# A change to a kernel

A Trainium2 kernel in Tile. Each change is traced through the code before it is run; then its result is given, and at the end why.

## The inputs

From the reference program:

~~~python
D_MODEL = 1024
BATCH = 1
SEQ = 512
DEPTH = 1
N_MEM = 256
EPS = 1e-6
MLSTM_HEADS = 4
MLSTM_HEAD_DIM = D_MODEL // MLSTM_HEADS
MLSTM_DIM = MLSTM_HEADS * MLSTM_HEAD_DIM
MLSTM_CHUNK = 128
CONV_WIDTH = 4
SGU_GROUPS = 8
SGU_GROUP_DIM = D_MODEL // SGU_GROUPS
SGU_DIM = SGU_GROUPS * SGU_GROUP_DIM
SGU_CHUNK = 128
N_BRANCH = 2
IN_WIDTHS = (2 * MLSTM_DIM, MLSTM_DIM, MLSTM_DIM, MLSTM_HEADS, MLSTM_HEADS, SGU_DIM, SGU_DIM, N_BRANCH * D_MODEL)
IN_DIM = sum(IN_WIDTHS)
SPLIT_POINTS = tuple(int(s) for s in np.cumsum(IN_WIDTHS)[:-1])
XATTN_HEADS = 4
XATTN_HEAD_DIM = D_MODEL // XATTN_HEADS
XATTN_DIM = XATTN_HEADS * XATTN_HEAD_DIM
MOE_GROUPS = 4
EXPERTS_PER_GROUP = 8
N_EXPERTS = MOE_GROUPS * EXPERTS_PER_GROUP
MOE_TOPK = 2
EXPERT_FF = D_MODEL // 2
MOE_BLOCK = 128
kernel_name = 'hybrid_mlstm_sgu_xattn_hmoe'
~~~

The reference program's inputs, by name, type and shape:

~~~text
x: float32 [1, 512, 1024]
mem: float32 [1, 256, 1024]
norm_mix_g: float32 [1, 1024]
w_in: float32 [1, 1024, 8200]
b_gate: float32 [1, 2048]
b_if: float32 [1, 8]
conv_w: float32 [1, 4, 2048]
conv_b: float32 [1, 2048]
mh_norm_g: float32 [1, 1024]
sgu_norm_g: float32 [1, 1024]
w_s: float32 [1, 8, 128, 128]
b_s: float32 [1, 8, 128]
w_out: float32 [1, 1024, 1024]
norm_x_g: float32 [1, 1024]
norm_mem_g: float32 [1, 1024]
w_xq: float32 [1, 1024, 1024]
w_xkv: float32 [1, 1024, 2048]
w_xo: float32 [1, 1024, 1024]
norm_moe_g: float32 [1, 1024]
w_rg: float32 [1, 1024, 4]
b_rg: float32 [1, 4]
w_re: float32 [1, 1024, 32]
b_re: float32 [1, 32]
w1: float32 [1, 32, 1024, 512]
w3: float32 [1, 32, 1024, 512]
w2: float32 [1, 32, 512, 1024]
norm_f_g: float32 [1024]
~~~

## The kernel

This version passes the check below. Parts that the changes do not touch are left out, as marked.

~~~python
from collections import deque
from contextlib import ExitStack
import numpy as np
import concourse.bass as bass
import concourse.tile as tile
from concourse import mybir
from concourse._compat import with_exitstack
import concourse._compat as _compat
def _warn_once_fixed(msg, *args, **kwargs):
    pass
_compat.warn_once_per_call_stack = _warn_once_fixed
_compat.log.warn_once_per_call_stack = _warn_once_fixed
try:
    import concourse.bass as _b
    _b.log.warn_once_per_call_stack = _warn_once_fixed
except Exception:
    pass
F32 = mybir.dt.float32
F32R = mybir.dt.float32r
BF = mybir.dt.bfloat16
I32 = mybir.dt.int32
AF = mybir.ActivationFunctionType
OP = mybir.AluOpType
AX = mybir.AxisListType
P = 128
D = 1024
S = 512
T = S // P
NMEM = 256
TM = NMEM // P
H = 4
DH = 256
EPS = 1e-6
NE = 32
FF = 512
CAP = 64
BIG = 1e30
SLOT = 2048
NSLOT = 18
LATE = 15
NAMES = {}
@with_exitstack
def trunk(ctx: ExitStack, tc: tile.TileContext, a: dict, out: bass.AP, dbg=None):
    nc = tc.nc
    PE, DV, AC, PO = nc.tensor, nc.vector, nc.scalar, nc.gpsimd
    cst = ctx.enter_context(tc.tile_pool(name="cst", bufs=1))
    big = ctx.enter_context(tc.tile_pool(name="big", bufs=1))
    psp = ctx.enter_context(tc.tile_pool(name="psp", bufs=1, space=bass.MemoryType.PSUM))
    ctx.enter_context(tc.manual_schedule())
    def dump(name, ap):
        if dbg is not None and name in dbg:
            nc.sync.dma_start(dbg[name], ap)
    def view(pool, shape, dt, name, tag, bufs, width):
        free = shape[1:]
        NAMES.setdefault(tag, set()).add(name)
        n = int(np.prod(free))
        t = pool.tile([P, n], dt, name=name, tag=tag, bufs=bufs, padded_shape=[P, width])[0:shape[0]]
        if len(free) == 2:
            t = t.rearrange("p (a b) -> p a b", b=free[1])
        elif len(free) == 3:
            t = t.rearrange("p (a b c) -> p a b c", b=free[1], c=free[2])
        return t
    def slot(shape, dt=F32, name="m8"):
        return view(big, shape, dt, name, "m8", NSLOT, SLOT * (2 if dt == BF else 1))
    def k4(shape, dt=F32, name="k4"):
        return view(big, shape, dt, name, "k4", 5, 1028)
    def k2(shape, dt=F32, name="k2"):
        return view(big, shape, dt, name, "k2", 9, (S + 3) * (2 if dt == BF else 1))
    def sm(shape, dt=F32, name="sm"):
        return view(big, shape, dt, name, "sm", 24, 16)
    def md(shape, dt=F32, name="md"):
        return view(big, shape, dt, name, "md", 5, 128)
    def bank(shape, dt=F32, name="ps"):
        return view(psp, shape, dt, name, "ps", 8, 512)
    def rows(w, r0, n, c0, nc_):
        return w[r0:r0 + n, c0:c0 + nc_].rearrange("(k p) c -> p k c", p=P)
    w_in, w_out, w_xq, w_xkv, w_xo = (a[n][0] for n in ("w_in", "w_out", "w_xq", "w_xkv", "w_xo"))
    x_sb = cst.tile([P, T, D], F32, name="x_sb")
    xr = a["x"][0].rearrange("(t p) d -> p t d", p=P)
    def load_x(t):
        nc.sync.dma_start(x_sb[:, t], xr[:, t])
    load_x(0)
    def bcast(v, n, tl):
        nc.gpsimd.dma_start(tl, bass.AP(tensor=v.tensor, offset=v.offset, ap=[[0, P], [1, n]]))
    def gain(name, src, eng=None):
        g = k4([P, D], name=name)
        (eng or nc.gpsimd).dma_start(g, bass.AP(tensor=src.tensor, offset=src.offset, ap=[[0, P], [1, D]]))
        return g
    g_mix = gain("g_mix", a["norm_mix_g"], nc.scalar)
    ident = cst.tile([P, P], F32, name="ident")
    PO.memset(ident, 0.0)
    PO.affine_select(ident, ident, pattern=[[-1, P]], base=0, channel_multiplier=1,
                     compare_op=OP.not_equal, fill=1.0)
    mhalf = cst.tile([P, 16], F32, name="mhalf")
    PO.memset(mhalf, -0.5)
    class Stream:
        def __init__(self, items):
            self.items, self.raw, self.cut = items, {}, {}
        def load(self, i):
            if i < len(self.items) and i not in self.raw:
                w, r0, c0 = self.items[i]
                t = slot([P, 4, 512], name="raw")
                nc.sync.dma_start(t, rows(w, r0, 512, c0, 512))
                self.raw[i] = t
        def split(self, i):
            if i < len(self.items) and i not in self.cut:
                self.load(i)
                raw = self.raw[i]
                hi = slot([P, 4, 512], F32R, name="whi")
                lo = slot([P, 4, 512], F32R, name="wlo")
                for q in range(2):
                    s = slice(2 * q, 2 * q + 2)
                    AC.copy(hi[:, s], raw[:, s])
                    DV.tensor_sub(lo[:, s], raw[:, s], hi[:, s].bitcast(F32))
                self.cut[i] = (hi, lo)
        def at(self, i):
            self.split(i)
            return self.cut[i]
        def ahead(self, i):
            self.split(i + 1)
            self.load(i + 2)
            self.load(i + 3)
    Q0, V0, O0, I0, U0, SV0, G0 = 0, 2048, 3072, 4096, 4104, 5128, 6152
    order = []
    def blk(w, c0):
        order.extend([(w, 0, c0), (w, 512, c0)])
    for hb in range(2):
        c = hb * 512
        for c0 in (V0, Q0, Q0 + 1024, O0, G0):
            blk(w_in, c0 + c)
    for c0 in (SV0, SV0 + 512):
        blk(w_in, c0)
    for hb in range(2):
        blk(w_in, U0 + hb * 512)
# ... lines 135 to 145 left out
    ws = Stream(order)
    pos = [0]
    def nxt():
        r = ws.at(pos[0])
        pos[0] += 1
        return r
    def ahead():
        ws.ahead(pos[0] - 1)
    side = deque()
    def pump(n=1):
        while n > 0 and side:
            try:
                next(side[0])
                n -= 1
            except StopIteration:
                side.popleft()
    def drain():
        pump(10 ** 6)
    def rstd_of(ssq, n, width, r=None):
        m = sm([P, n], name="ms")
        DV.tensor_scalar(m, ssq, 1.0 / width, EPS, op0=OP.mult, op1=OP.add)
        if r is None:
            r = sm([P, n], name="rs")
        PO.tensor_tensor(r, m, mhalf[:, :n], op=OP.pow)
        return r
    def norm_tok(src, g, dst):
        ssq = sm([P, 1], name="ssq")
        AC.activation(dst, src, AF.Square, accum_out=ssq)
        r = rstd_of(ssq, 1, D)
        DV.scalar_tensor_tensor(dst, src, r, g, op0=OP.mult, op1=OP.mult)
    def transposed(src, hi, lo, t):
        ps = bank([P, 4, P], name="pT")
        for k in range(4):
            PE.transpose(ps[:, k], src[:, k * P:(k + 1) * P], ident)
        ts = slice(t * P, (t + 1) * P)
        AC.copy(hi[:, :, ts], ps)
        DV.tensor_sub(lo[:, :, ts], ps, hi[:, :, ts].bitcast(F32))
    def xparts(n=S):
        return ([slot([P, 4, n], F32R, name=f"xh{i}") for i in range(2)],
                [slot([P, 4, n], F32R, name=f"xl{i}") for i in range(2)])
    def turn(xs, parts, t):
        for i in range(2):
            transposed(xs[:, i * 512:(i + 1) * 512], parts[0][i], parts[1][i], t)
    def norms(n, src, g, parts):
        xs = {}
        for t in range(n + 2):
            if t >= 2:
                turn(xs.pop(t - 2), parts, t - 2)
            if t < n:
                xs[t] = k4([P, D], name="xs")
                norm_tok(src(t), g, xs[t])
            yield
    def three(ps, lh, ll, rh, rl, first, last):
        PE.matmul(ps, lh, rh, start=first, stop=False)
        PE.matmul(ps, ll, rh, start=False, stop=False)
        PE.matmul(ps, lh, rl, start=False, stop=last)
    def tok_unit(ps, parts, kh, w, t, first, last, mid=None):
        hi, lo = w
        ts = slice(t * P, (t + 1) * P)
        for k in range(4):
            if k == 2 and mid:
                mid(t)
            three(ps, parts[0][kh][:, k, ts], parts[1][kh][:, k, ts], hi[:, k], lo[:, k],
                  first and k == 0, last and k == 3)
# ... lines 210 to 224 left out
    def block_T(parts, evac, pumps=1, n=S):
        ps = {}
        for kh in range(2):
            hi, lo = nxt()
            ahead()
            for m in range(4):
# ... lines 231 to 233 left out
                for k in range(4):
                    first, last = kh == 0 and k == 0, kh == 1 and k == 3
                    xh, xl = parts[0][kh][:, k], parts[1][kh][:, k]
                    PE.matmul(ps[m], hi[:, k, ms], xh, start=first, stop=False)
                    PE.matmul(ps[m], hi[:, k, ms], xl, start=False, stop=False)
                    PE.matmul(ps[m], lo[:, k, ms], xh, start=False, stop=last)
                if kh == 1:
                    evac(m, ps[m])
                pump(pumps)
    ws.load(0)
    load_x(1)
    ws.load(1)
    load_x(2)
    load_x(3)
    xn = xparts()
    x0 = {}
    def norm0(t):
        x0[t] = k4([P, D], name="xs")
        norm_tok(x_sb[:, t], g_mix, x0[t])
    vrow = md([96, P], name="vrow")
    nc.sync.dma_start(vrow[0:64], a["conv_w"][0].rearrange("j (c p) -> (j c) p", p=P))
    nc.sync.dma_start(vrow[64:80], a["conv_b"][0].rearrange("(c p) -> c p", p=P))
    nc.sync.dma_start(vrow[80:88], a["b_s"][0])
    nc.sync.dma_start(vrow[88:96], a["norm_moe_g"][0].rearrange("(c p) -> c p", p=P))
    vec = cst.tile([P, 96], F32, name="vec")
    wif = cst.tile([P, 8, 8], F32, name="wif")
    nc.sync.dma_start(wif, w_in[:, I0:I0 + 8].rearrange("(k p) c -> p k c", p=P))
    bif = cst.tile([64, 1], F32, name="bif")
    b_if = a["b_if"]
    nc.sync.dma_start(bif[0:4], b_if[0, 0:4].rearrange("(h o) -> h o", o=1))
    nc.sync.dma_start(bif[32:36], b_if[0, 4:8].rearrange("(h o) -> h o", o=1))
    norm0(0)
    turn(x0[0], xn, 0)
    ws.split(0)
    norm0(1)
    maskbig = md([P, P], name="maskbig")
    PO.memset(maskbig, 0.0)
    PO.affine_select(maskbig, maskbig, pattern=[[1, P]], base=0, channel_multiplier=-1,
                     compare_op=OP.is_ge, fill=BIG)
    sel_ = k2([4, 4, P], name="sel_")
    PO.memset(sel_, 1.0)
    PO.affine_select(sel_, sel_, pattern=[[-1, 4], [0, P]], base=0, channel_multiplier=1,
                     compare_op=OP.is_equal, fill=0.0)
    sel = k2([4, 4, P], F32R, name="sel")
    ones_r = md([4, P], name="ones_r")
    PO.memset(ones_r, 1.0)
    def pre0(t):
        if t + 2 < T:
            norm0(t + 2)
        if t + 1 < T:
            turn(x0[t + 1], xn, t + 1)
    vt = {}
    qk = {}
    og = {}
    ya = {}
    g_mh = None
    def v_block(hb):
        for hh in range(2):
            vt[2 * hb + hh] = k4([P, T, DH + 1], name="v")
            PO.memset(vt[2 * hb + hh][:, :, DH:DH + 1], 1.0)
        def evac(t, ps):
            for hh in range(2):
                AC.copy(vt[2 * hb + hh][:, t, 0:DH], ps[:, hh * DH:(hh + 1) * DH])
        block_tok(xn, evac, pre=pre0 if hb == 0 else None)
    def qk_block(hb, which):
        dst = slot([P, 4, S], name="qk")
        qk[which, hb] = dst
        def evac(m, ps):
            cb = which * 8 + hb * 4 + m
            xp = k2([P, S + 3], name="xp")
            PO.memset(xp[:, 0:3], 0.0)
            AC.copy(xp[:, 3:], ps)
            acc = k2([P, S], name="cacc")
            AC.activation(acc, ps, AF.Identity, bias=vec[:, 64 + cb:65 + cb],
# ... lines 308 to 313 left out
        def silu(m):
            if m >= 0:
                AC.activation(dst[:, m], accs[m], AF.Silu)
# ... lines 317 to 319 left out
    def if_block():
# ... lines 321 to 341 left out
        AC.activation(e, e, AF.Exp, scale=-1.0)
        AC.activation(e, e, AF.Ln, bias=1.0)
        DV.scalar_tensor_tensor(f, f, 0.0, e, op0=OP.min, op1=OP.subtract)
        yield
        lf = k2([4, S], name="glf")
        AC.copy(lf, f)
        b = k2([4, S], name="gb")
        for j in range(T):
            js = slice(j * P, (j + 1) * P)
            DV.tensor_tensor_scan(b[:, js], ones_r, lf[:, js], 0.0, op0=OP.mult, op1=OP.add)
        ap = gi
        DV.tensor_sub(ap, ap, b)
        mx = k2([4, S], name="mx")
        mt = lf
        for j in range(T):
            js = slice(j * P, (j + 1) * P)
            ini = 0.0 if j == 0 else mt[:, j * P - 1:j * P]
            DV.tensor_tensor_scan(mx[:, js], ap[:, js], ap[:, js], ini, op0=OP.max, op1=OP.max)
            DV.tensor_add(mt[:, js], b[:, js], mx[:, js])
        yield
        off = k4([4, 6, P], name="off")
        n = 0
        srcs = {}
        for i in range(T):
            cur = ap[:, i * P:(i + 1) * P]
            srcs[i, i] = cur
            for j in range(i + 1, T):
                DV.tensor_scalar(off[:, n], cur, b[:, j * P - 1:j * P], None, op0=OP.add)
                cur = off[:, n]
                srcs[i, j] = cur
                n += 1
        yield
        yield
        pc = bank([P, 14, 4], name="pcol")
        for n, kk in enumerate(sorted(srcs)):
            PE.transpose(pc[:, n], srcs[kk], ident[0:4, 0:4])
        for j in range(T):
            PE.transpose(pc[:, 10 + j], mt[:, j * P:(j + 1) * P], ident[0:4, 0:4])
        cols = cst.tile([P, 14, 4], F32, name="cols")
        AC.copy(cols[:, 0:10], pc[:, 0:10])
        AC.activation(cols[:, 10:14], pc[:, 10:14], AF.Exp, scale=-1.0)
        idx = {kk: n for n, kk in enumerate(sorted(srcs))}
        AC.copy(sel, sel_)
        mxh, mxl = k2([4, S], F32R, name="mxh"), k2([4, S], F32R, name="mxl")
        AC.copy(mxh, mx)
        DV.tensor_sub(mxl, mx, mxh.bitcast(F32))
        gates["g"] = (mxh, mxl, cols, idx)
    gates = {}
    def mlstm(hb):
        mxh, mxl, cols, idx = gates["g"]
        hns = slot([P, T, 512], name="ya")
        ya[hb] = hns
        yield
        for hh in range(2):
            h = 2 * hb + hh
            q, k = qk[0, hb], qk[1, hb]
            mb = bank([P, S], name="mb")
            PE.matmul(mb, sel[:, h], mxh, start=True, stop=False)
            PE.matmul(mb, sel[:, h], mxl, start=False, stop=True)
            st = {}
            for i in range(T):
                n = (T - i) * P
                ps = bank([P, S], name="sc")[:, 0:n]
                for c in range(2):
                    PE.matmul(ps, k[:, 2 * hh + c, i * P:(i + 1) * P], q[:, 2 * hh + c, i * P:],
                              start=c == 0, stop=c == 1)
                de = k2([P, S], name="de")
                dg = md([P, P], name="dg")
                DV.tensor_tensor(dg, mb[:, i * P:(i + 1) * P], maskbig, op=OP.add)
                for j in range(i, T):
                    AC.activation(de[:, (j - i) * P:(j - i + 1) * P],
                                  dg if j == i else mb[:, j * P:(j + 1) * P], AF.Exp, scale=-1.0,
                                  bias=cols[:, idx[i, j], h:h + 1])
                st[i] = k2([P, n], name="st")
                DV.scalar_tensor_tensor(st[i], ps, DH ** -0.5, de[:, 0:n], op0=OP.mult, op1=OP.mult)
                yield
            for j in range(T):
                ps = bank([P, S], name="pv")
                for i in range(j + 1):
                    PE.matmul(ps[:, 0:DH + 1], st[i][:, (j - i) * P:(j - i + 1) * P],
                              vt[h][:, i], start=i == 0, stop=i == j)
                nd = sm([P, 1], name="nd")
                DV.tensor_scalar(nd, ps[:, DH:DH + 1], -1.0, cols[:, 10 + j, h:h + 1], op0=OP.mult, op1=OP.max)
                DV.tensor_tensor(nd, ps[:, DH:DH + 1], nd, op=OP.max)
# ... lines 426 to 436 left out
    def o_block(hb):
        og[hb] = slot([P, T, 512], name="og")
        def evac(t, ps):
            AC.activation(og[hb][:, t], ps, AF.Sigmoid)
        block_tok(xn, evac)
    def gate_evac(c0, use):
        bg = k2([P, 512], name="bg")
        bcast(a["b_gate"][0, c0:c0 + 512], 512, bg)
        def evac(t, ps):
            z = k2([P, 512], name="gz")
            DV.tensor_tensor(z, ps, bg, op=OP.add)
            AC.activation(z, z, AF.Sigmoid)
            use(t, z)
        return evac
    def gated(hb):
        for t in range(T):
            DV.tensor_mul(ya[hb][:, t], ya[hb][:, t], og[hb][:, t])
            yield
# ... lines 455 to 458 left out
        PO.affine_select(wsn, wsn, pattern=[[0, 8], [-1, P]], base=0, channel_multiplier=1,
                         compare_op=OP.is_ge, fill=0.0)
        sgw["t"] = slot([P, 8, P], name="wsT")
        for _ in range(4):
# ... lines 463 to 484 left out
        def use(t, z, hb=hb):
            DV.tensor_mul(og[hb][:, t], og[hb][:, t], z)
# ... lines 487 to 491 left out
    svq = cst.tile([P, 2, T], F32, name="svq")
    def sv_block(hb):
        sv[hb] = slot([P, T, 512], name="sv")
        def evac(t, ps):
            AC.activation(sv[hb][:, t], ps, AF.Gelu_apprx_tanh)
            sq = k2([P, 512], name="sq")
            AC.activation(sq, sv[hb][:, t], AF.Square, accum_out=svq[:, hb, t:t + 1])
        block_tok(xn, evac)
# ... lines 500 to 510 left out
    def u_block(hb):
        ub[hb] = slot([P, T, 512], name="ub")
        def evac(t, ps):
            AC.activation(ub[hb][:, t], ps, AF.Gelu_apprx_tanh)
        block_tok(xn, evac)
    def mix(hb):
        for gl in range(4):
            g = hb * 4 + gl
            gs = slice(gl * P, (gl + 1) * P)
            ps = bank([P, T, P], name="mixp")
            PE.matmul(ps, sgw["t"][:, g], sv[hb][:, :, gs], start=True, stop=True)
            DV.scalar_tensor_tensor(ub[hb][:, :, gs], ps, vec[:, 80 + g:81 + g], ub[hb][:, :, gs],
                                    op0=OP.add, op1=OP.mult)
            yield
    yT = ([], [])
    def turn_y(hb):
        for i in range(2):
            yT[i].append(slot([P, 4, S], F32R, name=f"y{'hl'[i]}"))
        for t in range(T):
            transposed(ya[hb][:, t], yT[0][hb], yT[1][hb], t)
            yield
# ... lines 532 to 536 left out
        def use(t, z, hb=hb):
            DV.tensor_mul(z, z, ub[hb][:, t])
            DV.tensor_add(ya[hb][:, t], ya[hb][:, t], z)
        block_tok(xn, gate_evac(D + hb * 512, use))
        drain()
    def half_tok(parts, kh, c, pumps=1):
        w = nxt()
        ahead()
        for t in range(T):
            ps = bank([P, 512], name="acc")
            tok_unit(ps, parts, kh, w, t, True, True)
            xs = x_sb[:, t, c * 512:(c + 1) * 512]
            DV.tensor_add(xs, xs, ps)
            pump(pumps)
# ... lines 551 to 555 left out
    def mem_src(t):
        return mem_sb[t]
# ... lines 558 to 570 left out
    wt = {}
    def half_load(w, r0, nr, name):
        k = nr // P
        t = slot([P, k, 2048 // k], name=name)
        nc.sync.dma_start(t, w(r0, nr))
        return t
    def block_loads(tag, e):
        def of(w):
            if isinstance(e, int):
                return lambda r0, n: w[e, r0:r0 + n].rearrange("(k p) c -> p k c", p=P)
            return lambda r0, n: w[bass.ds(e, 1), r0:r0 + n].rearrange("o (k p) c -> p (o k) c", p=P)
        r = []
        for kh in range(2):
            for n, w in (("1", w1), ("3", w3)):
                r.append(((tag, n, kh), lambda w=w, kh=kh, n=n: half_load(of(w), kh * 512, 512, "we" + n)))
        for kh in range(2):
            r.append(((tag, "2", kh), lambda kh=kh: half_load(of(w2), kh * 256, 256, "we2")))
        return r
# ... lines 589 to 591 left out
    def moe_load(n):
        for _ in range(min(n, len(todo))):
            k, f = todo.popleft()
            wt[k] = f()
# ... lines 596 to 600 left out
        def evac(t, ps, c=c):
            cs = slice(c * 512, (c + 1) * 512)
            AC.copy(vm[0][:, t, cs], ps)
            DV.tensor_sub(vm[1][:, t, cs], ps, vm[0][:, t, cs].bitcast(F32))
        block_tok(mparts, evac, nt=TM)
    for c in range(2):
        def evac(m, ps, c=c):
            kc = 4 * c + m
            AC.copy(kt[0][:, kc], ps)
            DV.tensor_sub(kt[1][:, kc], ps, kt[0][:, kc].bitcast(F32))
# ... lines 611 to 614 left out
    def attn(hb):
# ... lines 616 to 638 left out
        def turn_p(hh, tp):
            if tp == 0:
                pTs[hh] = [k4([P, TM, S], F32R, name="pT_sb") for _ in range(2)]
            pr = prs[hh, tp]
            pt = bank([P, TM, 2, P], name="pT")
            for m in range(TM):
                for tt in range(2):
                    PE.transpose(pt[:, m, tt], pr[:, tt, m * P:(m + 1) * P], ident)
            hi, lo = (x[:, :, tp * 256:(tp + 1) * 256] for x in pTs[hh])
            pt = pt.rearrange("p m a b -> p m (a b)")
            AC.copy(hi, pt)
            DV.tensor_sub(lo, pt, hi.bitcast(F32))
        def pv(hh, eb):
            h = 2 * hb + hh
            ps = bank([P, S], name="po")
            for m in range(TM):
                es = slice(h * DH + eb * P, h * DH + (eb + 1) * P)
                three(ps, vm[0][:, m, es], vm[1][:, m, es], pTs[hh][0][:, m], pTs[hh][1][:, m],
                      m == 0, m == TM - 1)
            kk = 2 * hh + eb
            AC.copy(oT[0][hb][:, kk], ps)
            DV.tensor_sub(oT[1][hb][:, kk], ps, oT[0][hb][:, kk].bitcast(F32))
        for f, hh, i in ((score, 0, 0), (score, 0, 1), (score, 1, 0), (turn_p, 0, 0), (score, 1, 1),
                         (turn_p, 0, 1), (turn_p, 1, 0), (pv, 0, 0), (turn_p, 1, 1), (pv, 0, 1),
                         (pv, 1, 0), (pv, 1, 1)):
            f(hh, i)
            yield
    for hb in range(2):
        qx[hb] = [slot([P, 4, S], F32R, name=f"qx{i}") for i in range(2)]
        def evac(m, ps, hb=hb):
            AC.copy(qx[hb][0][:, m], ps)
            DV.tensor_sub(qx[hb][1][:, m], ps, qx[hb][0][:, m].bitcast(F32))
        block_T(xq_in, evac, pumps=2)
# ... lines 672 to 674 left out
    half_tok(oT, 0, 1, pumps=2)
    drain()
    moe_load(5)
    wr = k2([P, 8, 36], name="wr")
    nc.gpsimd.dma_start(wr[:, :, 0:4], a["w_rg"][0].rearrange("(k p) c -> p k c", p=P))
    nc.gpsimd.dma_start(wr[:, :, 4:36], a["w_re"][0].rearrange("(k p) c -> p k c", p=P))
    br = cst.tile([P, 36], F32, name="br")
    bcast(a["b_rg"][0], 4, br[:, 0:4])
    bcast(a["b_re"][0], 32, br[:, 4:36])
    io8 = cst.tile([P, 8], F32, name="io8")
    PO.iota(io8, pattern=[[1, 8]], base=-8, channel_multiplier=0, allow_small_or_imprecise_dtypes=True)
    io64 = cst.tile([P, CAP], F32, name="io64")
    PO.iota(io64, pattern=[[1, CAP]], base=0, channel_multiplier=0, allow_small_or_imprecise_dtypes=True)
    io7 = cst.tile([P, 7], F32, name="io7")
    PO.iota(io7, pattern=[[CAP, 7]], base=CAP, channel_multiplier=0, allow_small_or_imprecise_dtypes=True)
    io32 = cst.tile([P, NE], F32, name="io32")
    PO.iota(io32, pattern=[[1, NE]], base=0, channel_multiplier=0, allow_small_or_imprecise_dtypes=True)
    tri = cst.tile([P, P], BF, name="tri")
    PO.memset(tri, 1.0)
    PO.affine_select(tri, tri, pattern=[[1, P]], base=0, channel_multiplier=-1, compare_op=OP.is_gt, fill=0.0)
    identb = cst.tile([P, P], BF, name="identb")
    AC.copy(identb, ident)
    onesb = cst.tile([P, P], BF, name="onesb")
    PO.memset(onesb, 1.0)
    g_col = vec[:, 88:96]
    DV.tensor_tensor(wr, wr, g_col[:, :, None].to_broadcast([P, 8, 36]), op=OP.mult)
    lg = cst.tile([P, T, 36], F32, name="lg")
    ssq2 = cst.tile([P, T, 2], F32, name="ssq2")
    rr = cst.tile([P, T], F32, name="rr")
    rr3 = cst.tile([P, T, 3], BF, name="rr3")
    x3 = [slot([P, T, D], BF, name=f"x3{i}") for i in range(3)]
    xT, xd = {}, {}
    def r_half(t, i):
        cs = slice(i * 512, (i + 1) * 512)
        ps = bank([P, 4, P], name="pT")
        for k in range(4):
            PE.transpose(ps[:, k], x_sb[:, t, (4 * i + k) * P:(4 * i + k + 1) * P], ident)
        sq = k2([P, 512], name="sq")
        AC.activation(sq, x_sb[:, t, cs], AF.Square, accum_out=ssq2[:, t, i:i + 1])
        xT[t, i] = k2([P, 4, P], name="xT")
        (DV.tensor_copy if (t, i) == (T - 1, 1) else AC.copy)(xT[t, i], ps)
        if i == 1:
            sq_ = sm([P, 1], name="sq2")
            DV.tensor_add(sq_, ssq2[:, t, 0:1], ssq2[:, t, 1:2])
            rstd_of(sq_, 1, D, rr[:, t:t + 1])
    pl = {}
    def r_logits(t, i):
        if i == 0:
            pl[t] = bank([P, 36], name="pl")
        for k in range(4):
            PE.matmul(pl[t], xT[t, i][:, k], wr[:, 4 * i + k], start=i == 0 and k == 0, stop=i == 1 and k == 3)
        if i == 1:
            DV.scalar_tensor_tensor(lg[:, t], pl[t], rr[:, t:t + 1], br, op0=OP.mult, op1=OP.add)
    def r_parts0(t, i):
        cs = slice(i * 512, (i + 1) * 512)
        AC.copy(x3[0][:, t, cs], x_sb[:, t, cs])
        xd[t, i] = k2([P, 512], name="xd")
        (PO if i == 1 and t >= 1 else DV).tensor_tensor(xd[t, i], x_sb[:, t, cs], x3[0][:, t, cs],
                                                           op=OP.subtract)
    def r_parts1(t, i):
        cs = slice(i * 512, (i + 1) * 512)
        AC.copy(x3[1][:, t, cs], xd[t, i])
        PO.tensor_tensor(x3[2][:, t, cs], xd[t, i], x3[1][:, t, cs], op=OP.subtract)
    def routing(i):
        yield
        for t in range(T - 1):
            r_half(t, i)
            if t >= 1:
                if i == 1 and t == 1:
                    r_logits(0, 0)
                    r_logits(0, 1)
                r_parts0(t - 1, i)
                if t >= 2:
                    r_parts1(t - 2, i)
            if i == 0 or t < T - 2:
                yield
        if i == 0:
            r_half(T - 1, i)
            r_logits(2, 0)
            r_logits(3, 0)
        else:
            r_logits(1, 0)
            r_half(T - 1, i)
# ... lines 758 to 764 left out
        r_parts1(T - 1, i)
    side.append(routing(0))
    half_tok(oT, 1, 0)
    moe_load(NSLOT - 12)
    side.append(routing(1))
    half_tok(oT, 1, 1)
    drain()
    moe_load(4)
    dump("x2", x_sb)
    dump("lg", lg)
    def b2(ap, shape):
        return ap.to_broadcast(shape)
    def first_max(v, n, nm):
        m = sm([P, T, 1], name="mx" + nm)
        DV.tensor_reduce(m, v, axis=AX.X, op=OP.max)
        eq = md([P, T, n], name="eq" + nm)
        DV.tensor_tensor(eq, v, b2(m, [P, T, n]), op=OP.is_equal)
        io = io8[:, None, 0:n].to_broadcast([P, T, n])
        DV.tensor_tensor(eq, eq, io, op=OP.mult)
        ix = sm([P, T, 1], name="ix" + nm)
        DV.tensor_reduce(ix, eq, axis=AX.X, op=OP.min)
        oh = md([P, T, n], name="oh" + nm)
        DV.tensor_tensor(oh, io, b2(ix, [P, T, n]), op=OP.is_equal)
        return m, oh
    gl, el = lg[:, :, 0:4], lg[:, :, 4:36]
    gm, goh = first_max(gl, 4, "g")
    em = md([P, T, 4, 8], name="em")
    DV.tensor_tensor(em, el.rearrange("p t (g e) -> p t g e", g=4),
                     goh[:, :, :, None].to_broadcast([P, T, 4, 8]), op=OP.mult)
    eg = md([P, T, 8], name="eg")
    DV.tensor_reduce(eg, em.rearrange("p t g e -> p t e g"), axis=AX.X, op=OP.add)
    m1, oh1 = first_max(eg, 8, "1")
    eg2 = md([P, T, 8], name="eg2")
    DV.scalar_tensor_tensor(eg2, oh1, -3e38, eg, op0=OP.mult, op1=OP.add)
    m2, oh2 = first_max(eg2, 8, "2")
    def spread(dst, src):
        DV.tensor_tensor(dst.rearrange("p t (g e) -> p t g e", g=4),
                         goh[:, :, :, None].to_broadcast([P, T, 4, 8]),
                         src[:, :, None, :].to_broadcast([P, T, 4, 8]), op=OP.mult)
    ch = md([P, T, 8], name="ch")
    DV.tensor_add(ch, oh1, oh2)
    A = cst.tile([P, T, NE], BF, name="A")
    spread(A, ch)
    pp = bank([P, 5, NE], name="pp")
    for t in range(T + 1):
        for s in range(min(t + 1, T)):
            PE.matmul(pp[:, t], tri if s == t else onesb, A[:, s], start=s == 0,
                      stop=s == min(t, T - 1))
    off_ = md([P, T, NE], name="offm")
    DV.tensor_scalar(off_, A, 4096.0, -4096.0, op0=OP.mult, op1=OP.add)
    posm = cst.tile([P, T, NE], F32, name="posm")
    DV.tensor_tensor(posm, pp[:, 0:T], off_, op=OP.add)
    dump("posm", posm)
    def gating():
        ge = md([P, T, 4], name="gexp")
        DV.tensor_tensor(ge, gl, b2(gm, [P, T, 4]), op=OP.subtract)
        AC.activation(ge, ge, AF.Exp)
        gs = sm([P, T, 1], name="gsum")
        DV.tensor_reduce(gs, ge, axis=AX.X, op=OP.add)
        dd = sm([P, T, 1], name="dd")
        DV.tensor_sub(dd, m2, m1)
        AC.activation(dd, dd, AF.Exp)
        den = sm([P, T, 1], name="den")
        DV.scalar_tensor_tensor(den, dd, 1.0, gs, op0=OP.add, op1=OP.mult)
        g1 = sm([P, T, 1], name="g1")
        DV.reciprocal(g1, den)
# ... lines 831 to 833 left out
        DV.tensor_tensor(gt8, oh1, b2(g1, [P, T, 8]), op=OP.mult)
        gt8b = md([P, T, 8], name="gt8b")
        DV.tensor_tensor(gt8b, oh2, b2(g2, [P, T, 8]), op=OP.mult)
# ... lines 837 to 854 left out
        DV.tensor_reduce(nxr, nx, axis=AX.X, op=OP.add)
        DV.tensor_copy(flag, nxr)
        one = md([P, NE], name="one")
        DV.tensor_scalar(one, io32, float(LATE), None, op0=OP.is_ge)
        DV.tensor_sub(nxr, nxr, one)
        DV.tensor_scalar(nxr, nxr, 0.0, None, op0=OP.max)
        DV.memset(one, 1.0)
        DV.tensor_tensor_scan(cume, one, nxr, 0.0, op0=OP.mult, op1=OP.add)
    g3 = cst.tile([P, T, NE, 3], BF, name="g3")
    cume = cst.tile([P, NE], F32, name="cume")
    flag = cst.tile([P, NE], I32, name="flag")
    def over(j, name):
        le = md([P, NE], name="le")
        DV.tensor_scalar(le, cume, j, None, op0=OP.is_le)
        ej = sm([P, 1], name="ej")
        DV.tensor_reduce(ej, le, axis=AX.X, op=OP.add)
        DV.tensor_tensor(le, le, cume, op=OP.mult)
        b = sm([P, 1], name="bj")
        DV.tensor_reduce(b, le, axis=AX.X, op=OP.max)
# ... lines 874 to 879 left out
        DV.tensor_scalar(oe, io32, ej, None, op0=OP.is_equal)
        ei = cst.tile([P, 1], I32, name="ei" + name)
# ... lines 882 to 884 left out
        cur = cst.tile([P, T, 1], F32, name="cur" + name)
        DV.tensor_reduce(cur, pr, axis=AX.X, op=OP.add)
        DV.tensor_scalar(cur, cur, b, None, op0=OP.add)
        gg = cst.tile([P, T, 1, 3], BF, name="gov" + name)
# ... lines 889 to 894 left out
        return ei, cur, gg
    def onehot(oh, i, ps_):
        DV.tensor_tensor(oh[:, :, i], io64[:, None, :].to_broadcast([P, T, CAP]),
                         ps_.to_broadcast([P, T, CAP]), op=OP.is_equal)
    def gather(oh, i, n, xg, h, ps=None):
        if ps is None:
            ps = bank([P, 4, n * CAP], name="pg")
        for k in range(4):
            kk = 4 * h + k
            for t in range(T):
                for q in range(3):
                    PE.matmul(ps[:, k], x3[q][:, t, kk * P:(kk + 1) * P],
                              oh[:, t, i:i + n].rearrange("p n c -> p (n c)"),
                              start=t == 0 and q == 0, stop=t == T - 1 and q == 2)
        DV.tensor_tensor(xg[:, 4 * h:4 * h + 4, i * CAP:(i + n) * CAP], ps,
                         g_col[:, 4 * h:4 * h + 4, None].to_broadcast([P, 4, n * CAP]), op=OP.mult)
    def gates_of(oh, gs_, pg=None):
        n = len(gs_)
        if pg is None:
            pg = bank([P, n, 3], name="pgate")
        for i, g in enumerate(gs_):
            for t in range(T):
                PE.matmul(pg[0:64, i], oh[:, t, i], rr3[:, t], start=t == 0, stop=t == T - 1)
                PE.matmul(pg[64:128, i], oh[:, t, i], g(t), start=t == 0, stop=t == T - 1)
        gc = sm([P, n], name="gc")
        DV.tensor_reduce(gc, pg, axis=AX.X, op=OP.add)
        return gc
    def slots_T(oh, n):
        pt = bank([P, T, P], BF, name="pOT")
        for t in range(T):
            PE.transpose(pt[0:n * CAP, t], oh[:, t].rearrange("p n c -> p (n c)"), identb)
        oT_ = k2([P, T, P], F32R, name="ohT")
        AC.copy(oT_[0:n * CAP], pt[0:n * CAP])
        return oT_
    def up(w, xg, par, loads=0, ps=None):
        if ps is None:
            ps = bank([P, FF], name="h13")
        xs_ = slice(par * CAP, (par + 1) * CAP)
        for k in range(8):
            for i, n in enumerate("13"):
                PE.matmul(ps[i * 64:(i + 1) * 64], xg[:, k, xs_], w[n, k // 4][:, k % 4],
                          start=k == 0, stop=k == 7)
            if k % 4 == 3:
                moe_load(loads)
        return ps
    def act(ps, gc):
        si = k2([P, FF], name="si")
        AC.activation(si[64:128], ps[0:64], AF.Silu, scale=gc[0:64])
        hh = k2([P, FF], name="hh")
        DV.scalar_tensor_tensor(hh[64:128], ps[64:128], gc[64:128], si[64:128], op0=OP.mult, op1=OP.mult)
        return hh
    def turn_h(hh, pt=None):
        if pt is None:
            pt = bank([P, 4, 64], name="phT")
        for f in range(4):
            PE.transpose(pt[:, f], hh[64:128, f * P:(f + 1) * P], ident[64:128, 64:128])
        hT = k2([P, 4, 64], name="hT")
        AC.copy(hT, pt)
        return hT
    def down(w, hT, po=None):
        if po is None:
            po = bank([P, 512], name="po")
        for f in range(4):
            for dh in range(2):
                PE.matmul(po[dh * 64:(dh + 1) * 64], hT[:, f], w["2", f // 2][:, f % 2, dh * 512:(dh + 1) * 512],
                          start=f == 0, stop=f == 3)
        return po
    def parts(po, o_h, o_l, par):
        for dh in range(2):
            d_, s_ = slice(par * 64, par * 64 + 64), slice(dh * 64, dh * 64 + 64)
            AC.copy(o_h[dh][d_], po[s_])
            DV.tensor_sub(o_l[dh][d_], po[s_], o_h[dh][d_].bitcast(F32))
    def combine(oT_, o_h, o_l, n, ts=range(T)):
        r = slice(0, n * CAP)
        for t in ts:
            for dh in range(2):
                cs = slice(dh * 512, (dh + 1) * 512)
                ps = bank([P, 512], name="pc")
                PE.matmul(ps, oT_[r, t], o_h[dh][r], start=True, stop=False)
                PE.matmul(ps, oT_[r, t], o_l[dh][r], start=False, stop=True)
                DV.tensor_add(x_sb[:, t, cs], x_sb[:, t, cs], ps)
    def halves(f, name):
        t = f([P, 2, 512], F32R, name=name)
        return [t[:, 0], t[:, 1]]
    def block(w, pos_, gate_):
        pa, pb = bank([P, 512], name="pa"), bank([P, 512], name="pb")
        oh = k2([P, T, 1, CAP], BF, name="oh")
        onehot(oh, 0, pos_)
        xg = k2([P, 8, CAP], name="xg1")
        for h in range(2):
            gather(oh, 0, 1, xg, h, pa[:, 0:4 * CAP].rearrange("p (k c) -> p k c", k=4))
        gc = gates_of(oh, [gate_], pb[:, 0:3].rearrange("p (n q) -> p n q", n=1))
        oT_ = slots_T(oh, 1)
        hh = act(up(w, xg, 0, ps=pa), gc[:, 0:1])
        po = down(w, turn_h(hh, pb[:, 0:4 * CAP].rearrange("p (k c) -> p k c", k=4)), pa)
        o_h, o_l = halves(k4, "o_h"), halves(k4, "o_l")
        parts(po, o_h, o_l, 0)
        for t in range(T):
            for dh in range(2):
                cs = slice(dh * 512, (dh + 1) * 512)
                ps = (pb, pa)[dh]
                PE.matmul(ps, oT_[0:64, t], o_h[dh][0:64], start=True, stop=False)
                PE.matmul(ps, oT_[0:64, t], o_l[dh][0:64], start=False, stop=True)
                DV.tensor_add(x_sb[:, t, cs], x_sb[:, t, cs], ps)
    def of_expert(e):
        return {k[1:]: v for k, v in wt.items() if k[0] == e}
    def asked(e):
        return nc.values_load(flag[0:1, e:e + 1], min_val=0, max_val=7)
    def again(e, w, r):
        with tc.If(r > 0):
            pos2 = sm([P, T, 1], name="pos2")
            DV.tensor_scalar(pos2, posm[:, :, e:e + 1], -float(CAP), None, op0=OP.add)
            block(w, pos2, lambda t: g3[:, t, e])
    def left():
        total = cst.tile([P, 1], I32, name="total")
        DV.tensor_copy(total, cume[:, NE - 1:NE])
        more = nc.values_load(total[0:1, 0:1], min_val=0, max_val=NE)
        with tc.If(more > 0):
            jt = cst.tile([P, 1], F32, name="jt")
            PO.memset(jt, 0.0)
            with tc.For_i(0, more):
                ei1, cur1, gov1 = over(jt, "1")
                ov1 = nc.values_load(ei1[0:1, 0:1], engines=[mybir.EngineType.SP], min_val=0, max_val=NE - 1)
                w = {k[1:]: f() for k, f in block_loads("x", ov1)}
                block(w, cur1, lambda t: gov1[:, t, 0])
                DV.tensor_scalar(jt, jt, 1.0, None, op0=OP.add)
    oh = k2([P, T, 2, CAP], BF, name="oh")
# ... lines 1022 to 1029 left out
    NB = NE // 2
    for p in range(NB):
        for par in range(2):
# ... lines 1033 to 1040 left out
            if par == 0:
                if late:
                    combine(*late, ts=(0, 1))
                hT = turn_h(hh)
                oT_ = slots_T(oh, 2)
                if late:
                    combine(*late, ts=(2, 3))
                if p + 1 < NB:
                    ohn = k2([P, T, 2, CAP], BF, name="oh")
                    for i in range(2):
                        onehot(ohn, i, posm[:, :, e + 2 + i:e + 3 + i])
            elif p + 1 < NB:
                xgn = k4([P, 8, 2 * CAP], name="xg")
                gather(ohn, 0, 2, xgn, 0)
                hT = turn_h(hh)
                gcn = gates_of(ohn, [lambda t, f=f: g3[:, t, f] for f in (e + 1, e + 2)])
                gather(ohn, 0, 2, xgn, 1)
            else:
                again(e, w, asked(e))
                left()
                hT = turn_h(hh)
            inner = LATE <= e < NE - 1
            if inner:
                r = asked(e)
            po = down(w, hT)
            if inner:
                again(e, w, r)
            if par == 0:
                o_h = halves(k4, "o_h")
                o_l = halves(k4, "o_l")
            parts(po, o_h, o_l, par)
            if e < LATE:
                moe_load(2)
            elif inner:
                moe_load(6)
        late = (oT_, o_h, o_l, 2)
        if p + 1 < NB:
            oh, xg, gc = ohn, xgn, gcn
        if p == NB - 2:
            g_f = gain("g_f", a["norm_f_g"])
    of = out[0].rearrange("(t p) d -> p t d", p=P)
    ys, sl, rl = {}, {}, {}
    def l_square(t):
        ys[t] = k4([P, D], name="yo")
        sl[t] = sm([P, 1], name="ssq")
        AC.activation(ys[t], x_sb[:, t], AF.Square, accum_out=sl[t])
    def l_scale(t, cs, split):
        y = ys[t][:, cs]
        if split:
            AC.activation(y, x_sb[:, t, cs], AF.Copy, scale=rl[t])
            PO.tensor_tensor(y, y, g_f[:, cs], op=OP.mult)
        else:
            DV.scalar_tensor_tensor(y, x_sb[:, t, cs], rl[t], g_f[:, cs], op0=OP.mult, op1=OP.mult)
        nc.sync.dma_start(of[:, t, cs], y)
    for t in range(T):
        combine(*late, ts=(t,))
        if t >= 1:
            rl[t - 1] = rstd_of(sl[t - 1], 1, D)
        l_square(t)
        if t >= 2:
            l_scale(t - 2, slice(0, D), False)
    dump("x3", x_sb)
    rl[T - 1] = rstd_of(sl[T - 1], 1, D)
    l_scale(T - 2, slice(0, D), False)
    l_scale(T - 1, slice(512, D), True)
    l_scale(T - 1, slice(0, 512), False)
_INS = ['x', 'mem', 'norm_mix_g', 'w_in', 'b_gate', 'b_if', 'conv_w', 'conv_b', 'mh_norm_g', 'sgu_norm_g',
        'w_s', 'b_s', 'w_out', 'norm_x_g', 'norm_mem_g', 'w_xq', 'w_xkv', 'w_xo', 'norm_moe_g', 'w_rg', 'b_rg',
        'w_re', 'b_re', 'w1', 'w3', 'w2', 'norm_f_g']
def kernel(**inputs):
    import concourse.bacc as _bacc
    from concourse.bass_utils import run_bass_kernel_spmd as _run
    nc = _bacc.Bacc("TRN2", target_bir_lowering=False, num_devices=1)
    arrays, args = {}, {}
    for name in _INS:
        v = np.ascontiguousarray(inputs[name])
        arrays[f"in_{name}"] = v
        args[name] = nc.dram_tensor(f"in_{name}", v.shape, mybir.dt.from_np(v.dtype), kind="ExternalInput").ap()
    o = nc.dram_tensor("out_0", (1, S, D), F32, kind="ExternalOutput").ap()
# ... lines 1120 to 1124 left out
~~~

## The check

Each version is built for the chip and then run in the instruction-level simulator with its race detector on. The run must end, and the outputs must be finite and agree with the reference within bounds. A version can fail by a data race, a semaphore race, a deadlock, NaN or inf, wrong values, a read of memory that it has not written, or a refusal by the build. The simulator fills memory that was never written with NaN and refuses most reads of bytes that still belong to an earlier tile. Tile gives a tile its slot at its first write; tiles of one tag take their slots in the order in which the code first writes them, while other ready work may be reordered; a deadlock over slots is found when the kernel is built.

## Change 1, to the kernel above

~~~diff
--- before.py
+++ after.py
@@ -38,6 +38,8 @@
 SLOT = 2048
 NSLOT = 18
 LATE = 15
+EA = 2
+YY = 5
 NAMES = {}
 @with_exitstack
 def trunk(ctx: ExitStack, tc: tile.TileContext, a: dict, out: bass.AP, dbg=None):
@@ -93,6 +95,17 @@
                      compare_op=OP.not_equal, fill=1.0)
     mhalf = cst.tile([P, 16], F32, name="mhalf")
     PO.memset(mhalf, -0.5)
+    maskbig = md([P, P], name="maskbig")
+    PO.memset(maskbig, 0.0)
+    PO.affine_select(maskbig, maskbig, pattern=[[1, P]], base=0, channel_multiplier=-1,
+                     compare_op=OP.is_ge, fill=BIG)
+    sel_ = k2([4, 4, P], name="sel_")
+    PO.memset(sel_, 1.0)
+    PO.affine_select(sel_, sel_, pattern=[[-1, 4], [0, P]], base=0, channel_multiplier=1,
+                     compare_op=OP.is_equal, fill=0.0)
+    sel = k2([4, 4, P], F32R, name="sel")
+    ones_r = md([4, P], name="ones_r")
+    PO.memset(ones_r, 1.0)
     class Stream:
         def __init__(self, items):
             self.items, self.raw, self.cut = items, {}, {}
@@ -100,19 +113,21 @@
             if i < len(self.items) and i not in self.raw:
                 w, r0, c0 = self.items[i]
                 t = slot([P, 4, 512], name="raw")
-                nc.sync.dma_start(t, rows(w, r0, 512, c0, 512))
+                n = 2 if i == 0 else 4
+                for k in range(0, 4, n):
+                    nc.sync.dma_start(t[:, k:k + n], rows(w, r0 + k * P, n * P, c0, 512))
                 self.raw[i] = t
-        def split(self, i):
-            if i < len(self.items) and i not in self.cut:
+        def split(self, i, qs=range(2)):
+            if i >= len(self.items) or i in self.cut and 0 in qs:
+                return
+            if 0 in qs:
                 self.load(i)
-                raw = self.raw[i]
-                hi = slot([P, 4, 512], F32R, name="whi")
-                lo = slot([P, 4, 512], F32R, name="wlo")
-                for q in range(2):
-                    s = slice(2 * q, 2 * q + 2)
-                    AC.copy(hi[:, s], raw[:, s])
-                    DV.tensor_sub(lo[:, s], raw[:, s], hi[:, s].bitcast(F32))
-                self.cut[i] = (hi, lo)
+                self.cut[i] = [slot([P, 4, 512], F32R, name=n) for n in ("whi", "wlo")]
+            raw, (hi, lo) = self.raw[i], self.cut[i]
+            for q in qs:
+                s = slice(2 * q, 2 * q + 2)
+                AC.copy(hi[:, s], raw[:, s])
+                (PO if i + q == 1 else DV).tensor_tensor(lo[:, s], raw[:, s], hi[:, s].bitcast(F32), op=OP.subtract)
         def at(self, i):
             self.split(i)
             return self.cut[i]
@@ -263,20 +278,10 @@
     nc.sync.dma_start(bif[0:4], b_if[0, 0:4].rearrange("(h o) -> h o", o=1))
     nc.sync.dma_start(bif[32:36], b_if[0, 4:8].rearrange("(h o) -> h o", o=1))
     norm0(0)
+    ws.split(0, (0,))
     turn(x0[0], xn, 0)
-    ws.split(0)
     norm0(1)
-    maskbig = md([P, P], name="maskbig")
-    PO.memset(maskbig, 0.0)
-    PO.affine_select(maskbig, maskbig, pattern=[[1, P]], base=0, channel_multiplier=-1,
-                     compare_op=OP.is_ge, fill=BIG)
-    sel_ = k2([4, 4, P], name="sel_")
-    PO.memset(sel_, 1.0)
-    PO.affine_select(sel_, sel_, pattern=[[-1, 4], [0, P]], base=0, channel_multiplier=1,
-                     compare_op=OP.is_equal, fill=0.0)
-    sel = k2([4, 4, P], F32R, name="sel")
-    ones_r = md([4, P], name="ones_r")
-    PO.memset(ones_r, 1.0)
+    ws.split(0, (1,))
     def pre0(t):
         if t + 2 < T:
             norm0(t + 2)
@@ -370,8 +375,8 @@
                 cur = off[:, n]
                 srcs[i, j] = cur
                 n += 1
-        yield
-        yield
+        for _ in range(YY):
+            yield
         pc = bank([P, 14, 4], name="pcol")
         for n, kk in enumerate(sorted(srcs)):
             PE.transpose(pc[:, n], srcs[kk], ident[0:4, 0:4])
@@ -391,7 +396,6 @@
         mxh, mxl, cols, idx = gates["g"]
         hns = slot([P, T, 512], name="ya")
         ya[hb] = hns
-        yield
         for hh in range(2):
             h = 2 * hb + hh
             q, k = qk[0, hb], qk[1, hb]
@@ -681,8 +685,19 @@
     br = cst.tile([P, 36], F32, name="br")
     bcast(a["b_rg"][0], 4, br[:, 0:4])
     bcast(a["b_re"][0], 32, br[:, 4:36])
-    io8 = cst.tile([P, 8], F32, name="io8")
-    PO.iota(io8, pattern=[[1, 8]], base=-8, channel_multiplier=0, allow_small_or_imprecise_dtypes=True)
+    fm = k2([P, 512], name="fm")
+    lim, ge, at = {}, {}, 0
+    def piece(n):
+        nonlocal at
+        at += T * n
+        return fm[:, at - T * n:at].rearrange("p (t n) -> p t n", n=n)
+    for n in (4, 8):
+        lim[n] = piece(n)
+        PO.memset(lim[n], 3.4e38)
+        PO.memset(lim[n][:, :, 0:1], -3.4e38)
+    for i, n in enumerate((4, 8, 8)):
+        ge[i] = piece(n + 1)
+        PO.memset(ge[i], 0.0)
     io64 = cst.tile([P, CAP], F32, name="io64")
     PO.iota(io64, pattern=[[1, CAP]], base=0, channel_multiplier=0, allow_small_or_imprecise_dtypes=True)
     io7 = cst.tile([P, 7], F32, name="io7")
@@ -698,7 +713,8 @@
     PO.memset(onesb, 1.0)
     g_col = vec[:, 88:96]
     DV.tensor_tensor(wr, wr, g_col[:, :, None].to_broadcast([P, 8, 36]), op=OP.mult)
-    lg = cst.tile([P, T, 36], F32, name="lg")
+    gl = cst.tile([P, T, 4], F32, name="gl")
+    el = cst.tile([P, T, NE], F32, name="el")
     ssq2 = cst.tile([P, T, 2], F32, name="ssq2")
     rr = cst.tile([P, T], F32, name="rr")
     rr3 = cst.tile([P, T, 3], BF, name="rr3")
@@ -724,7 +740,8 @@
         for k in range(4):
             PE.matmul(pl[t], xT[t, i][:, k], wr[:, 4 * i + k], start=i == 0 and k == 0, stop=i == 1 and k == 3)
         if i == 1:
-            DV.scalar_tensor_tensor(lg[:, t], pl[t], rr[:, t:t + 1], br, op0=OP.mult, op1=OP.add)
+            for l, c in ((gl, slice(0, 4)), (el, slice(4, 36))):
+                DV.scalar_tensor_tensor(l[:, t], pl[t][:, c], rr[:, t:t + 1], br[:, c], op0=OP.mult, op1=OP.add)
     def r_parts0(t, i):
         cs = slice(i * 512, (i + 1) * 512)
         AC.copy(x3[0][:, t, cs], x_sb[:, t, cs])
@@ -771,32 +788,27 @@
     drain()
     moe_load(4)
     dump("x2", x_sb)
-    dump("lg", lg)
     def b2(ap, shape):
         return ap.to_broadcast(shape)
-    def first_max(v, n, nm):
-        m = sm([P, T, 1], name="mx" + nm)
-        DV.tensor_reduce(m, v, axis=AX.X, op=OP.max)
-        eq = md([P, T, n], name="eq" + nm)
-        DV.tensor_tensor(eq, v, b2(m, [P, T, n]), op=OP.is_equal)
-        io = io8[:, None, 0:n].to_broadcast([P, T, n])
-        DV.tensor_tensor(eq, eq, io, op=OP.mult)
-        ix = sm([P, T, 1], name="ix" + nm)
-        DV.tensor_reduce(ix, eq, axis=AX.X, op=OP.min)
-        oh = md([P, T, n], name="oh" + nm)
-        DV.tensor_tensor(oh, io, b2(ix, [P, T, n]), op=OP.is_equal)
+    def first_max(v, n, i):
+        run = md([P, T, n], name="run")
+        flat = [x.rearrange("p t n -> p (t n)") for x in (run, lim[n], v)]
+        DV.tensor_tensor_scan(*flat, 0.0, op0=OP.min, op1=OP.max)
+        m = run[:, :, n - 1:n]
+        DV.tensor_tensor(ge[i][:, :, 1:n + 1], run, b2(m, [P, T, n]), op=OP.is_equal)
+        oh = md([P, T, n], name="ohf")
+        DV.tensor_sub(oh, ge[i][:, :, 1:n + 1], ge[i][:, :, 0:n])
         return m, oh
-    gl, el = lg[:, :, 0:4], lg[:, :, 4:36]
-    gm, goh = first_max(gl, 4, "g")
+    gm, goh = first_max(gl, 4, 0)
     em = md([P, T, 4, 8], name="em")
     DV.tensor_tensor(em, el.rearrange("p t (g e) -> p t g e", g=4),
                      goh[:, :, :, None].to_broadcast([P, T, 4, 8]), op=OP.mult)
     eg = md([P, T, 8], name="eg")
     DV.tensor_reduce(eg, em.rearrange("p t g e -> p t e g"), axis=AX.X, op=OP.add)
-    m1, oh1 = first_max(eg, 8, "1")
+    m1, oh1 = first_max(eg, 8, 1)
     eg2 = md([P, T, 8], name="eg2")
     DV.scalar_tensor_tensor(eg2, oh1, -3e38, eg, op0=OP.mult, op1=OP.add)
-    m2, oh2 = first_max(eg2, 8, "2")
+    m2, oh2 = first_max(eg2, 8, 2)
     def spread(dst, src):
         DV.tensor_tensor(dst.rearrange("p t (g e) -> p t g e", g=4),
                          goh[:, :, :, None].to_broadcast([P, T, 4, 8]),
@@ -953,17 +965,17 @@
         return hT
     def down(w, hT, po=None):
         if po is None:
-            po = bank([P, 512], name="po")
+            po = [bank([P, 512], name="po") for _ in range(2)]
         for f in range(4):
             for dh in range(2):
-                PE.matmul(po[dh * 64:(dh + 1) * 64], hT[:, f], w["2", f // 2][:, f % 2, dh * 512:(dh + 1) * 512],
+                PE.matmul(po[dh][dh * 64:(dh + 1) * 64], hT[:, f], w["2", f // 2][:, f % 2, dh * 512:(dh + 1) * 512],
                           start=f == 0, stop=f == 3)
         return po
     def parts(po, o_h, o_l, par):
         for dh in range(2):
             d_, s_ = slice(par * 64, par * 64 + 64), slice(dh * 64, dh * 64 + 64)
-            AC.copy(o_h[dh][d_], po[s_])
-            DV.tensor_sub(o_l[dh][d_], po[s_], o_h[dh][d_].bitcast(F32))
+            AC.copy(o_h[dh][d_], po[dh][s_])
+            DV.tensor_sub(o_l[dh][d_], po[dh][s_], o_h[dh][d_].bitcast(F32))
     def combine(oT_, o_h, o_l, n, ts=range(T)):
         r = slice(0, n * CAP)
         for t in ts:
@@ -986,7 +998,7 @@
         gc = gates_of(oh, [gate_], pb[:, 0:3].rearrange("p (n q) -> p n q", n=1))
         oT_ = slots_T(oh, 1)
         hh = act(up(w, xg, 0, ps=pa), gc[:, 0:1])
-        po = down(w, turn_h(hh, pb[:, 0:4 * CAP].rearrange("p (k c) -> p k c", k=4)), pa)
+        po = down(w, turn_h(hh, pb[:, 0:4 * CAP].rearrange("p (k c) -> p k c", k=4)), (pa, pa))
         o_h, o_l = halves(k4, "o_h"), halves(k4, "o_l")
         parts(po, o_h, o_l, 0)
         for t in range(T):
@@ -1066,8 +1078,10 @@
             if inner:
                 again(e, w, r)
             if par == 0:
-                o_h = halves(k4, "o_h")
-                o_l = halves(k4, "o_l")
+                if p + 1 < NB:
+                    o_h, o_l = halves(k4, "o_h"), halves(k4, "o_l")
+                else:
+                    o_h, o_l = ([slot([P, 512], F32R, name=n) for _ in range(2)] for n in ("o_hl", "o_ll"))
             parts(po, o_h, o_l, par)
             if e < LATE:
                 moe_load(2)
@@ -1084,26 +1098,29 @@
         ys[t] = k4([P, D], name="yo")
         sl[t] = sm([P, 1], name="ssq")
         AC.activation(ys[t], x_sb[:, t], AF.Square, accum_out=sl[t])
-    def l_scale(t, cs, split):
+    def l_scale(t, cs, eng=DV):
         y = ys[t][:, cs]
-        if split:
+        if eng is AC:
             AC.activation(y, x_sb[:, t, cs], AF.Copy, scale=rl[t])
             PO.tensor_tensor(y, y, g_f[:, cs], op=OP.mult)
         else:
-            DV.scalar_tensor_tensor(y, x_sb[:, t, cs], rl[t], g_f[:, cs], op0=OP.mult, op1=OP.mult)
+            eng.scalar_tensor_tensor(y, x_sb[:, t, cs], rl[t], g_f[:, cs], op0=OP.mult, op1=OP.mult)
         nc.sync.dma_start(of[:, t, cs], y)
+    whole = slice(0, D)
     for t in range(T):
         combine(*late, ts=(t,))
         if t >= 1:
             rl[t - 1] = rstd_of(sl[t - 1], 1, D)
         l_square(t)
-        if t >= 2:
-            l_scale(t - 2, slice(0, D), False)
+        if t == EA:
+            l_scale(0, whole)
     dump("x3", x_sb)
+    for t in range(1 if EA < 4 else 0, T - 2):
+        l_scale(t, whole)
     rl[T - 1] = rstd_of(sl[T - 1], 1, D)
-    l_scale(T - 2, slice(0, D), False)
-    l_scale(T - 1, slice(512, D), True)
-    l_scale(T - 1, slice(0, 512), False)
+    l_scale(T - 2, whole)
+    l_scale(T - 1, slice(512, D), AC)
+    l_scale(T - 1, slice(0, 512))
 _INS = ['x', 'mem', 'norm_mix_g', 'w_in', 'b_gate', 'b_if', 'conv_w', 'conv_b', 'mh_norm_g', 'sgu_norm_g',
         'w_s', 'b_s', 'w_out', 'norm_x_g', 'norm_mem_g', 'w_xq', 'w_xkv', 'w_xo', 'norm_moe_g', 'w_rg', 'b_rg',
         'w_re', 'b_re', 'w1', 'w3', 'w2', 'norm_f_g']
~~~

### Trace

1. Hunks, in order.
- Constants `EA = 2`, `YY = 5`.
- `maskbig`, `ones_r` (tag md), `sel_`, `sel` (tag k2) move ahead of `Stream`.
- `Stream.load`: item 0 comes in two DMAs. `split` takes `qs`; two half subtractions move to `PO` (tag m8).
- Start: `ws.split(0, (0,))` before `turn`, `(1,)` after `norm0(1)`.
- `if_block` waits `YY` yields instead of 2; `mlstm` loses one.
- `io8` goes; `fm` (k2, 512 wide) holds `lim` and `ge` pieces.
- `lg` becomes `gl` and `el`; `r_logits` writes both.
- `first_max` uses a scan; its maximum is a view of `run` (md).
- `down` and `parts` use two banks; `block` passes `(pa, pa)`.
- The last `o_h`/`o_l` come from m8; the final scaling is reordered.

2. Moved constants. `md`, `k2` and `BIG` are defined before the new place. md's first writes now run `maskbig`, `ones_r`, `vrow`: three of five slots. `sel` is still first written by `AC.copy(sel, sel_)`. Nothing here blocks.

3. `load` for i = 0: k takes 0 and 2, writing `t[:, 0:2]` from rows r0..r0+255 and `t[:, 2:4]` from r0+256..r0+511. All four row groups are covered. Other items use n = 4 and one DMA.

4. `split`. The test parses as `i >= len or (i in cut and 0 in qs)`.
- Call `(0,(0,))`: item 0 is not cut, so the slots are made and half 0 written.
- Call `(0,(1,))`: 0 is not in `qs`, so half 1 is written into the same pair.
- Later `at(0)` returns early, with both halves done.
- `i + q == 1` sends (0,1) and (1,0) to `PO`. The operands are all SBUF tiles, so the rule that GpSimd has no PSUM access is kept. The output is F32R; the Trainium skill does not say how GpSimd treats that dtype, but the same subtraction of float32 data is asked of it.
- m8 first writes: raw0, raw1, whi, wlo, then four x parts, 8 of 18.

5. Yields. `pump` exhausts `side[0]` before the next generator, so an `if_block` queued ahead of `mlstm` sets `gates["g"]` first. Where they are appended is in lines left out, so the effect of the new timing on k2 cannot be fully formed.

6. `fm`: pieces of T*n are 16, 32, 20, 36, 36, in all 140 of 512 columns. The memsets cover each piece, and column 0 of each `lim` is then set to -3.4e38, which fp32 can hold. Does one more lasting k2 tile starve routing? At the request for `xT[3,0]`, live tiles are `wr`, `fm`, `xT` of t = 0, 1, 2, `xd[1,0]`, perhaps `sq`, and the new one: 8 of 9. In routing(1) at `xT[1,1]`, printed lines give `wr`, `fm`, `xT[0,0]`, `xT[1,0]`, `xT[0,1]`, `sq` and the new tile: 7. The order within the omitted routing lines is not visible.

7. `r_logits`: columns 0:4 go to `gl[:, t]`, 4:36 to `el[:, t]`, with the matching slices of `br`. Those are the old slices of `lg`. Only one tensor operand of each is in PSUM.

8. `first_max` arithmetic. The scan computes max(min(lim, state), v), as the earlier use with `ones_r` and mult/add shows data0 meeting the state first. At each t's first element min gives -3.4e38, so the state restarts at v; elsewhere the state passes through. For v = (1, 3, 3, 2): run = (1, 3, 3, 3), equality = (0, 1, 1, 1), difference with the shifted piece = (0, 1, 0, 0). The first maximum is selected, as before. Values are right if it runs.

9. `first_max` storage. `return m, oh` now returns `m = run[:, :, n - 1:n]`, so the tile `run`, tag md with 5 slots, lives as long as `m`. Formerly `m` was `sm`, with 24 slots. How long do the results live?
- `gm` is read in `gating`: `DV.tensor_tensor(ge, gl, b2(gm, [P, T, 4]), op=OP.subtract)`.
- `m1` and `m2` are read in `gating`: `DV.tensor_sub(dd, m2, m1)`.
- `goh` is read by `spread`, after `ch`.
- `oh1` is read by `ch` and by `gt8` in `gating`.

10. md first writes by hand. The early `vrow`, `maskbig` and `ones_r`, and the `dg` tiles, have their readers earlier in the code.
- `run` (g): 1 live.
- `ohf` (g) = `goh`: 2.
- `em`: 3.
- `eg`: 4; its reduce is the last reader of `em`, which frees it.
- `run` (1): live `run_g, goh, eg, run_1`, 4.
- `ohf` (1) = `oh1`: live `run_g, goh, eg, run_1, oh1`, 5 of 5.
- `eg2`: a sixth is wanted by `DV.scalar_tensor_tensor(eg2, oh1, -3e38, eg, ...)`.

11. Can any of the five be freed before that write? `eg` is an input of this very instruction, and so is `oh1`. `goh` waits for `spread(A, ch)`, and `ch` depends on `oh2`, which depends on `eg2`. `run_g` waits for the `gating` subtraction, whose output `gexp` is itself an md tile first written later than `eg2`. `run_1` waits for `dd`, which needs `m2`, computed from `eg2`. No release can come first, and a slot is given only at the first write, so `eg2` waits for instructions that lie behind it.

12. Could reordering help? Tiles of one tag are first written in code order, so `gexp` cannot pass `eg2`; and `m2` is a data dependency. The definition `view(big, shape, dt, name, "md", 5, 128)` has no hunk, so the count stays 5. The call of `gating` is in an omitted line, yet even ignoring `run_g`'s exact reader it cannot precede, since `gating` reads `m2` and `oh2`. In the old code the live set at `eg2` was `goh, eg, oh1` plus itself, at most 4.

13. Remaining places. `down` now takes two banks; the halves dh = 0 and 1 write partitions 0-63 of one and 64-127 of the other, and `parts` reads `po[dh][s_]` accordingly; `block` passes one bank twice, as before. At the end `yo` takes four k4 slots beside `g_f`, five of five, with the last `o_h`/`o_l` moved to m8. Every `l_scale` follows its `rstd_of`: t = 0 at EA = 2, then 1, 2, 3.

14. Weighing. The md exhaustion at `eg2` is certain on every schedule and is found at slot allocation when the kernel is built, before any simulated value. The other places are lesser: k2 timing in the omitted lines and the F32R output on GpSimd. The forecast is a deadlock over md slots.

Verdict before the run: it deadlocks (chance of passing: 3 in 100).

### Result

The version deadlocked.

~~~text
DeadlockException: Deadlock detected!
Tile eg2_4936 (needed by I-4937, InstTensorScalarPtr from kernel.py::810) is waiting for a slot of tag 'md' of pool 'big' (bufs=5); all of that tag's slots are held by eg_4929, ohf_4925, ohf_4934, run_4922, run_4931.
Tile we3_5127 (needed by I-5128, InstDMACopy from kernel.py::579) is waiting for a slot of tag 'm8' of pool 'big' (bufs=18); all of that tag's slots are held by we1_4562, we1_4566, we1_4707, we1_4711, we1_4916, we1_4920, we2_4570, we2_4705, we2_4715, we2_4914, we3_4564, we3_4568, we3_4709, we3_4713, we3_4918, x30_4605, x31_4606, x32_4607.
If the tiles on a line above must be live at the same time, raise bufs= for their tag or give some of them another tag.
  line 1137, in kernel: with tile.TileContext(nc) as tc:
~~~

## Trying a fix

Steps 9 to 11 found it: the md slots are held by both run tiles (4922, 4931), both ohf tiles and eg_4929 when eg2_4936 asks for a sixth. The maxima need storage outside md that lasts until gating; fm has 372 unused columns.

~~~diff
--- before.py
+++ after.py
@@ -687,5 +687,5 @@
     bcast(a["b_re"][0], 32, br[:, 4:36])
     fm = k2([P, 512], name="fm")
-    lim, ge, at = {}, {}, 0
+    lim, ge, runs, at = {}, {}, {}, 0
     def piece(n):
         nonlocal at
@@ -698,4 +698,5 @@
     for i, n in enumerate((4, 8, 8)):
         ge[i] = piece(n + 1)
+        runs[i] = piece(n)
         PO.memset(ge[i], 0.0)
     io64 = cst.tile([P, CAP], F32, name="io64")
@@ -792,5 +793,5 @@
         return ap.to_broadcast(shape)
     def first_max(v, n, i):
-        run = md([P, T, n], name="run")
+        run = runs[i]
         flat = [x.rearrange("p t n -> p (t n)") for x in (run, lim[n], v)]
         DV.tensor_tensor_scan(*flat, 0.0, op0=OP.min, op1=OP.max)
~~~

At eg2 only goh, eg, oh1 and eg2 itself occupy md, four of five. The pieces of fm grow from 140 to 220 of 512 columns, so no SBUF is added. The three scans write disjoint pieces. The risk is that fm now holds its k2 slot until gating; wr and the routing tiles should be free by then. The two-bank down and the omitted pump timing remain lesser risks. Chance of passing: 82 in 100.

The patched version passed the check.

The pass confirms the diagnosis: with the scans' outputs in `fm`, the build orders every instruction and the values agree; the patched version was not run on a chip. The patch cures the fault for the check and keeps the scan and the view. It gives up some `k2` room, since `fm` now keeps its slot until `gating` has read the maxima. Storage outside `md` is one way out; the message names another, a larger `bufs` for the tag, which was not tried. No other place had to be mended for the check, and none of the other hunks was tested alone.

## Why change 1 failed

The rule that decides the case: a tile keeps its slot until its last access, read or write, accesses through a view included, and a tag's first writes keep code order, so a tile's first write is stuck when every slot of its tag is held by a tile whose last access cannot run before that write: here that access is the write itself, needs its result, or needs a later first write of the same tag. The order of first writes is the stated check's. Before the change each maximum had its own `sm` tile, one of 24, and the `md` tile `eq` was free after the reduce into `ix`.

On a chip. The build stops while the instructions are being ordered, so no program exists and nothing reaches a chip.

The trace in hindsight. Steps 9 to 12 decided it and hold. The message's holders are the five that step 10 counted. Steps 5 and 6 touched left-out lines and said so. The doubts about `k2` and about the F32R subtraction on `PO` are settled for the check only, since the patched version keeps those lines and passes. The trace did not foresee the message's second line, on `m8`, which is likely downstream: it went with the first, though no line of the patch touches that tag.

To carry over. When a change returns a slice of a work tile instead of a small tile of its own, count the live tiles of that tag at each later first write, including everything held until the slice's last reader.
